# Encoder layer: gated convolution, windowed attention, top-4 mixture of experts, final norm

A Trainium2 kernel in raw Bass, and a series of changes to it. Each change is traced through the code, then its result is given.

The kernel normalises 512 tokens, runs a gated convolution branch and windowed attention, projects and adds the residual, then routes each token to four of 32 experts in blocks of 112 rows. Each expert block streams twelve weight pieces: SP loads them into a six-slot ring `w_raw`, ScalarE copies a float32r high part into `w_high`, and VectorE or GpSimd subtracts to leave the low part in `w_low`; both of the latter have four slots. TensorE multiplies high and low parts in three products per tile, while VectorE, ScalarE and GpSimd form the limited SwiGLU between the up and down projections. Every engine runs its own stream, ordered against the others by semaphores: `raw_piece`, `high_ready`, `low_dve`, `low_pool` and `piece_used` carry the weight ring, and `wait_low` picks the low-part semaphore and count for a piece. A last phase gathers the four expert rows of each token and applies the final norm.

## The inputs

The reference program's inputs, by name, type and shape:

~~~text
x: float32 [1, 512, 1024]
g_mix: float32 [1, 1024]
w_in: float32 [1, 1024, 2560]
b_in: float32 [1, 2560]
conv_w: float32 [1, 31, 512]
conv_b: float32 [1, 512]
ln_g: float32 [1, 512]
ln_b: float32 [1, 512]
rpb: float32 [1, 8, 15, 31]
w_out: float32 [1, 1024, 1024]
b_out: float32 [1, 1024]
g_ffn: float32 [1, 1024]
w_router: float32 [1, 1024, 32]
b_router: float32 [1, 32]
w_gate: float32 [1, 32, 1024, 1024]
b_gate: float32 [1, 32, 1024]
w_up: float32 [1, 32, 1024, 1024]
b_up: float32 [1, 32, 1024]
w_down: float32 [1, 32, 1024, 1024]
b_down: float32 [1, 32, 1024]
g_final: float32 [1024]
~~~

## The kernel

This version passes the check below. Parts that the changes do not touch are left out, as marked.

~~~python
import numpy as np
import concourse.bass as bass
from concourse import mybir
from contextlib import ExitStack
F32 = mybir.dt.float32
DBG=[]
F32R = mybir.dt.float32r
BF16 = mybir.dt.bfloat16
I32 = mybir.dt.int32
U32 = mybir.dt.uint32
ALU = mybir.AluOpType
ACT = mybir.ActivationFunctionType
AX = mybir.AxisListType
P = 128
SEQ, D_MODEL = 512, 1024
GRID_W, N_ROWS = 64, 8
QB = 16
NQ = GRID_W // QB
D_CONV, CONV_K = 512, 31
PAD = CONV_K // 2
HEADS, HEAD_DIM = 8, 64
WIN_H, WIN_W = 8, 16
N_EXPERTS, TOP_K, D_FF = 32, 4, 1024
EPS = 1e-5
SWIGLU_LIMIT, SWIGLU_ALPHA = 7.0, 1.702
NEG = 1e30
KD = D_MODEL // P
CC = D_CONV // P
HALF = D_MODEL // 2
RPB_H, RPB_W = 2 * WIN_H - 1, 2 * WIN_W - 1
RPB_PITCH = 64
RUN = WIN_H * RPB_PITCH
CAP = 112
EXTRA = (SEQ - 1) // CAP
MAX_OVERFLOW = (SEQ * TOP_K - 1) // CAP
N_BLOCKS = N_EXPERTS + MAX_OVERFLOW
COLS = N_BLOCKS + 2 - N_BLOCKS % 2
NJ = NQ * TOP_K
UNITS = 7
PIECES, PIECE = 12, 2048
RAW_RING, SPLIT_RING = 6, 4
AHEAD = SPLIT_RING - 1
POOL_PIECES = (11,)
DVE_PIECES = [i for i in range(PIECES) if i not in POOL_PIECES]
def encoder_kernel(nc, x, g_mix, w_in, b_in, conv_w, conv_b, ln_g, ln_b, rpb, w_out, b_out,
                   g_ffn, w_router, b_router, w_gate, b_gate, w_up, b_up, w_down, b_down,
                   g_final, out):
    ctx = ExitStack()
    with ctx:
        def sb(name, shape, dt=F32):
            return ctx.enter_context(nc.sbuf_tensor(name, shape, dt))
        def sem(name):
            return ctx.enter_context(nc.semaphore(name))
        rpb_pad = nc.dram_tensor("rpb_pad", [QB, HEADS * RPB_H + 1, RPB_PITCH], F32, kind="Internal").ap()
        xn2_rows = nc.dram_tensor("xn2_rows", [SEQ, D_MODEL], F32, kind="Internal").ap()
        y_rows = nc.dram_tensor("y_rows", [N_BLOCKS * CAP, D_MODEL], F32, kind="Internal").ap()
        free = [-(-nc.sbuf_base // 64) * 64]
        def area(name, shape, dt=F32):
            at = free[0]
            align = 32
            size = int(np.prod(shape[1:])) * (2 if dt == BF16 else 4)
            free[0] = at + -(-size // align) * align
            DBG.append((name, at, size))
            return nc.alloc_sbuf_tensor_at(name, shape, dt, offset=at), at
        def sb(name, shape, dt=F32):
            return area(name, shape, dt)[0]
        def over(name, at, word, shape, dt=F32R):
            return nc.alloc_sbuf_tensor_at(name, shape, dt, offset=at + 4 * word)
        h = sb("h", [P, NQ, D_MODEL])
        ring, ring_at = area("ring", [P, UNITS, KD * HALF])
        area_a, a_at = area("area_a", [P, 4096])
        area_q, q_at = area("area_q", [P, 2048])
        area_k, k_at = area("area_k", [P, 2048])
        area_v, v_at = area("area_v", [P, 2048])
        area_u, u_at = area("area_u", [P, CC * (SEQ + 2 * PAD)])
        area_m, m_at = area("area_m", [P, 4096])
        area_t, t_at = area("area_t", [P, HEADS * 384])
        w_high = over("w_high", ring_at, 0, [P, SPLIT_RING, PIECE])
        w_raw = over("w_raw", ring_at, 2 * 4096, [P, RAW_RING, PIECE], F32)
        w_low = over("w_low", ring_at, 5 * 4096, [P, SPLIT_RING, PIECE])
        bias_gu = over("bias_gu", a_at, 0, [P, D_MODEL])
        bias_d = over("bias_d", a_at, 1024, [P, D_MODEL])
        xT_high = over("xT_high", k_at, 0, [P, KD, CAP])
        xT_low = over("xT_low", k_at, 1024, [P, KD, CAP])
        hT_high = over("hT_high", m_at, 2048, [P, KD, CAP])
        hT_low = over("hT_low", m_at, 3072, [P, KD, CAP])
        pos_1h = over("pos_1h", t_at, 0, [P, NJ, CAP])
        blk_1h = over("blk_1h", t_at, NJ * CAP, [P, NJ, COLS])
        iota_i = over("iota_i", m_at, 1024, [P, 384], I32)
        iota_u = area_m[:, 1408:1792]
        before = area_m[:, 1792:1920]
        def unit(s):
            return ring[:, s, :].rearrange("p (k f) -> p k f", k=KD)
        xnT = area_a[:, :].rearrange("p (k t) -> p k t", k=KD)
        qT = area_q[:, :].rearrange("p (k t) -> p k t", k=4)
        kT = area_k[:, :].rearrange("p (k t) -> p k t", k=4)
        v_sb = area_v[:, :].rearrange("p (n f) -> p n f", n=NQ)
        u_pad = area_u[:, :].rearrange("p (c t) -> p c t", c=CC)
        mixedT = area_m[:, :].rearrange("p (k t) -> p k t", k=KD)
        xn_tile = area_q[:, :].rearrange("p (b d) -> p b d", b=2)
        gmix_row = area_k[:, 0:1024]
        bout_row = area_k[:, 1024:2048]
        zeros = ring[:, 6, 0:D_MODEL]
        sg = area_v[:, 0:1024].rearrange("p (b t) -> p b t", b=2)
        stage = area_m[:, 0:1024].rearrange("p (s q) -> p s q", s=8)
        raw_bias = area_m[:, 2048:3072].rearrange("p (b t) -> p b t", b=2)
        mask = area_m[:, 3072:3072 + 896]
        sq = area_u[:, 0:1024].rearrange("p (b t) -> p b t", b=2)
        ln_rs = area_u[:, 1024:1536]
        silu_sig = area_u[:, 1536:2048]
        convT_out = [area_u[:, 0:512], area_u[:, 512:1024], area_u[:, 1024:1536], area_a[:, 3584:4096]]
        T_mid = area_t[:, :].rearrange("p (h t) -> p h t", h=HEADS)
        T_edge = ring[:, 0, :].rearrange("p (h e t) -> p h e t", h=HEADS, e=2)
        S_sb = area_a[:, 0:1152].rearrange("p (b t) -> p b t", b=3)
        P_sb = area_a[:, 1152:2304].rearrange("p (b t) -> p b t", b=3)
        PT_sb = area_a[:, 2304:3072].rearrange("p (b t) -> p b t", b=2)
        O_sb = area_a[:, 3072:3584]
        wr = area_t[:, 2048:2304].rearrange("p (k e) -> p k e", k=KD)
        br_row = area_t[:, 2304:2336]
        xn2 = area_a[:, :].rearrange("p (n d) -> p n d", n=NQ)
        xn2T = [a[:, :].rearrange("p (b k t) -> p b k t", b=2, k=KD) for a in (area_q, area_k)]
        gffn_row = area_v[:, 0:1024]
        gfin_row = area_v[:, 1024:2048]
        xg = area_m[:, 0:1024]
        y_sb = area_m[:, 1024:2048]
        bias_stage = area_v[:, 0:1024]
        g_lim = area_t[0:CAP, 0:1024].rearrange("p (b f) -> p b f", b=2)
        g_silu = area_t[0:CAP, 1024:2048].rearrange("p (b f) -> p b f", b=2)
        u_lim = area_q[0:CAP, 0:1024].rearrange("p (b f) -> p b f", b=2)
        h_tok = area_q[0:CAP, 1024:2048].rearrange("p (b f) -> p b f", b=2)
        exp_1h = area_u[:, 0:512].rearrange("p (i e) -> p i e", i=NJ)
        picked = area_u[:, 512:1024].rearrange("p (i e) -> p i e", i=NJ)
        cmp = area_u[:, 1024:1024 + MAX_OVERFLOW * N_EXPERTS]
        junk_norm = [area_t[:, 0:1024], area_t[:, 1024:2048]]
        junk = area_t[:, 0:1024]
        y_tok = ring[:, :, :].rearrange("p s f -> p (s f)").rearrange("p (i d) -> p i d", d=D_MODEL)
        rpb_tile = area_t[0:HEADS * RPB_H + 1, 2048:2048 + RPB_PITCH]
        neg_max, row_max, row_sum = (area_u[:, 2048 + 32 * i:2080 + 32 * i] for i in range(3))
        late_at = NJ * (CAP + COLS)
        top_val = area_t[:, late_at:late_at + 32].rearrange("p (n j) -> p n j", n=NQ)
        top_idx = over("top_idx", t_at, late_at + 32, [P, NQ, 8], U32)
        chosen = over("chosen", t_at, late_at + 64, [P, NQ, N_EXPERTS], BF16)
        tok_tab = over("tok_tab", t_at, late_at + 128, [CAP, COLS], I32)
        gates = area_t[:, late_at + 128 + COLS:late_at + 144 + COLS].rearrange("p (n j) -> p n j", n=NQ)
        gate_neg, gate_sum = (area_t[:, late_at + 144 + COLS + NQ * i:late_at + 148 + COLS + NQ * i] for i in range(2))
        first_slot, pos_i, slot = (over(name, t_at, 2048 + NJ * i, [P, NJ], I32)
                                   for i, name in enumerate(("first_slot", "pos_i", "slot")))
        ovf_exp = over("ovf_exp", t_at, 2048 + 3 * NJ, [1, MAX_OVERFLOW], I32)
        e_idx, rank, first_j, extra_j, is_extra, blk, pos, tmp_j = (area_q[:, NJ * i:NJ * (i + 1)] for i in range(8))
        counts, n_extra, first_extra, ovf_exp_f = (area_q[:, 128 + 32 * i:160 + 32 * i] for i in range(4))
        ovf_exp_f = ovf_exp_f[0:1, 0:MAX_OVERFLOW]
        cum = area_q[:, 256:256 + 4 * N_EXPERTS].rearrange("p (b e) -> p b e", b=2)
        ident = sb("ident", [P, P])
        mean_w, mean_at = area("mean_w", [P, P])
        selector = over("selector", mean_at, 0, [P, CAP])
        is_expert = sb("is_expert", [P, N_EXPERTS])
        ones_b = sb("ones_b", [P, P], BF16)
        before_b = sb("before_b", [P, P], BF16)
        colT = sb("colT", [P, 32])
        convT = sb("convT", [P, P])
        logits = convT[:, :].rearrange("p (n e) -> p n e", n=NQ)
        bq = sb("bq", [P, 4])
        p_int = sb("p_int", [P, 3], I32)
        c_flt = sb("c_flt", [P, 2])
        win_lo = sb("win_lo", [P, 3])
        win_hi = sb("win_hi", [P, 3])
        iota_f = sb("iota_f", [P, 128])
        thresholds = sb("thresholds", [P, EXTRA])
        tok_id = sb("tok_id", [P, NQ])
        minus_half = sb("minus_half", [P, 1])
        eps_col = sb("eps_col", [P, 1])
        ss = sb("ss", [P, 3 * NQ])
        ms = sb("ms", [P, 3 * NQ])
        rstd = sb("rstd", [P, 3 * NQ])
        row_inv = sb("row_inv", [P, 32])
        tok_now = sb("tok_now", [CAP, 1], I32)
        n_ovf = sb("n_ovf", [1, 1], I32)
        bank = [ctx.enter_context(nc.psum_tensor(f"bank{i}", [P, 512], F32)) for i in range(8)]
# ... lines 179 to 282 left out
        def row_bcast(ap, n, offset=0):
            return bass.AP(ap.tensor, ap.offset + offset, [[0, P], [1, n]])
        def by_block(ap):
            return ap[0].rearrange("(r n c) d -> n r c d", r=N_ROWS, c=QB)
# ... lines 287 to 290 left out
        def piece_src(i, e):
            if i < 8:
                mat, half, ks = (wg_v, wu_v)[i // 2 % 2], i // 4, i % 2
                return mat[e, :, 4 * ks:4 * ks + 4, half * HALF:(half + 1) * HALF]
            return wd_v[e, :, 2 * (i - 8):2 * (i - 8) + 2, :]
        def wait_low(eng, b, i):
            if i in POOL_PIECES:
                eng.wait_ge(low_pool, len(POOL_PIECES) * b + POOL_PIECES.index(i) + 1)
            else:
                eng.wait_ge(low_dve, len(DVE_PIECES) * b + DVE_PIECES.index(i) + 1)
        def keys_of(n):
            return max(n - 1, 0), min(n + 2, NQ)
        def table_of(n, hd):
            if n == 0:
                return T_edge[:, hd, 0, :]
            if n == NQ - 1:
                return T_edge[:, hd, 1, :]
            return T_mid[:, hd, :]
        steps = [(n, hd) for n in range(NQ) for hd in range(HEADS)]
        NS = len(steps)
# ... lines 311 to 322 left out
            for pair in range(HEADS // 2):
                if pair:
                    sp.wait_ge(tables_ready, 6 * pair)
                for r in range(N_ROWS):
                    start = (2 * pair * RPB_H + WIN_H - 1 - r) * RPB_PITCH + QB - 1
                    src = bass.AP(rpb_pad.tensor, rpb_pad.offset + start,
                                  [[copy_size - 1, QB], [RPB_H * RPB_PITCH, 2], [1, RUN]])
                    sp.dma_start(raw_bias[r * QB:(r + 1) * QB, :, :], src).then_inc(raw_loaded, 16)
            spare = y_rows[N_EXPERTS * CAP:, :].rearrange("(p i) (j f) -> p (i j) f", p=CAP, f=D_MODEL)
            sp.wait_ge(zeros_ready, 1)
            sp.dma_start(spare, zeros[0:CAP].unsqueeze(1).to_broadcast([CAP, spare.shape[1], spare.shape[2]])).then_inc(y_stored, 16)
            sp.wait_ge(y_stored, 16)
            sp.dma_start(unit(6), wout_v[:, :, 0:HALF]).then_inc(wout_loaded, 16)
            sp.wait_ge(proj_done, 8)
            sp.dma_start(unit(1), wout_v[:, :, HALF:]).then_inc(wout_loaded, 16)
            def load(i, e):
                src = piece_src(i, e)
                dst = w_raw[:, i % RAW_RING, :].rearrange("p (k f) -> p k f", f=src.shape[2])
                sp.dma_start(dst, src).then_inc(raw_piece[i % RAW_RING], 16)
            for i in range(2):
                load(i, 0)
            for g, i in ((12, 2), (16, 4)):
                sp.wait_ge(proj_done, g)
                load(i, 0)
                load(i + 1, 0)
            for i in range(RAW_RING, PIECES):
                wait_low(sp, 0, i - RAW_RING)
                load(i, 0)
            def weights(b, e):
                for i in range(PIECES):
                    if i < RAW_RING:
                        wait_low(sp, b - 1, i + RAW_RING)
                    else:
                        wait_low(sp, b, i - RAW_RING)
                    load(i, e)
            with sp.Fori(1, N_EXPERTS) as b:
                weights(b, b)
            sp.wait_ge(overflow_ready, 2)
            trips = sp.value_load(n_ovf[0:1, 0:1], min_val=0, max_val=MAX_OVERFLOW)
            with sp.If(trips > 0):
                with sp.Fori(N_EXPERTS, trips + N_EXPERTS) as b:
                    e = sp.value_load(ovf_exp[0:1, bass.ds(b - N_EXPERTS, 1)], min_val=0, max_val=N_EXPERTS - 1)
                    weights(b, e)
            for n in range(NQ):
                sp.wait_ge(final_ready, n + 1)
                sp.dma_start(out_blocks[n], y_tok[:, n * TOP_K, :]).then_inc(out_stored, 16)
            sp.wait_ge(out_stored, 16 * NQ)
        @block.gpsimd
        def _(pool):
            g = nc.gpsimd
            g.memset(minus_half[:, :], -0.5).then_inc(consts_ready, 1)
            g.memset(ident[:, :], 0.0).then_inc(consts_ready, 1)
            g.memset(ones_b[:, :], 1.0).then_inc(consts_ready, 1)
            g.memset(before, 1.0).then_inc(consts_ready, 1)
            g.memset(mean_w[:, :], 1.0 / D_CONV).then_inc(consts_ready, 1)
            g.memset(eps_col[:, :], EPS).then_inc(consts_ready, 1)
            pool.wait_ge(consts_ready, 6)
            g.affine_select(out=ident[:, :], in_=ident[:, :], compare_op=ALU.not_equal, fill=1.0,
                            base=0, pattern=[[-1, P]], channel_multiplier=1).then_inc(consts_ready, 1)
            g.affine_select(out=before, in_=before, compare_op=ALU.is_gt, fill=0.0,
                            base=0, pattern=[[1, P]], channel_multiplier=-1).then_inc(consts_ready, 1)
            g.memset(zeros, 0.0).then_inc(zeros_ready, 1)
            g.memset(rpb_tile[:, :], 0.0).then_inc(rpb_zeroed, 1)
            g.iota(iota_i[:, :], [[QB, 3], [0, N_ROWS], [1, QB]], base=0, channel_multiplier=0).then_inc(iotas_ready, 1)
            pool.wait_ge(consts_ready, 8)
            g.tensor_copy(before_b[:, :], before).then_inc(consts_ready, 1)
            g.iota(p_int[:, 0:1], [[0, 1]], base=0, channel_multiplier=1).then_inc(iotas_ready, 1)
            g.iota(iota_f[:, :], [[1, 128]], base=0, channel_multiplier=0,
                   allow_small_or_imprecise_dtypes=True).then_inc(iotas_ready, 1)
            g.iota(tok_id[:, :], [[P, NQ]], base=0, channel_multiplier=1,
                   allow_small_or_imprecise_dtypes=True).then_inc(iotas_ready, 1)
            g.iota(thresholds[:, :], [[CAP, EXTRA]], base=CAP, channel_multiplier=0,
                   allow_small_or_imprecise_dtypes=True).then_inc(iotas_ready, 1)
            g.memset(area_u[:, :], 0.0).then_inc(upad_zeroed, 1)
            pool.wait_ge(rpb_zeroed, 1)
            pool.dma_start(rpb_tile[0:HEADS * RPB_H, QB:QB + RPB_W],
                           rpb[0].rearrange("h a b -> (h a) b")).then_inc(rpb_tile_loaded, 16)
            def rstd_of(i, ready):
                g.tensor_scalar(ms[:, i:i + 1], ss[:, i:i + 1], 1.0 / D_MODEL, EPS, ALU.mult, ALU.add).then_inc(ms_ready, 1)
                pool.wait_ge(ms_ready, i + 1)
                g.tensor_tensor(rstd[:, i:i + 1], ms[:, i:i + 1], minus_half[:, :], ALU.pow).then_inc(rstd_ready, 1)
            for n in range(NQ):
                pool.wait_ge(ss_ready, n + 1)
                rstd_of(n, ss_ready)
            pool.wait_ge(bout_loaded, 16)
            for n in range(NQ):
                pool.wait_ge(xn_ready, n + 1)
                g.tensor_tensor(h[:, n, :], h[:, n, :], bout_row, ALU.add).then_inc(xb_ready, 1)
            pool.wait_ge(mask_step, 13)
            for hd in range(HEADS):
                pool.wait_ge(raw_loaded, 16 * N_ROWS * (hd // 2 + 1))
                raw = raw_bias[:, hd % 2, :].rearrange("p (r w) -> p r w", r=N_ROWS)
                for kind, (dst, m0, m1, o) in enumerate(((T_mid[:, hd, :], 0, 3, 0), (T_edge[:, hd, 0, :], 1, 3, 384),
                                                         (T_edge[:, hd, 1, :], 0, 2, 640))):
                    w = (m1 - m0) * P
                    src = raw[:, :, m0 * QB:m1 * QB].rearrange("p r (m c) -> p m r c", c=QB)
                    g.tensor_tensor(dst.rearrange("p (m r c) -> p m r c", r=N_ROWS, c=QB), src,
                                    mask[:, o:o + w].rearrange("p (m r c) -> p m r c", r=N_ROWS, c=QB),
                                    ALU.add).then_inc(tables_ready, 1)
            for c in range(CC):
                pool.wait_ge(ln_rs_ready, 1)
                g.tensor_tensor(mixedT[:, c, :], mixedT[:, c, :], ln_rs, ALU.mult).then_inc(ln_scaled, 1)
            for c in range(CC):
                pool.wait_ge(silu_sig_ready, c + 1)
                g.tensor_scalar(mixedT[:, c, :], mixedT[:, c, :], colT[:, 24 + c:25 + c], colT[:, 28 + c:29 + c],
                                ALU.mult, ALU.add).then_inc(ln_affine, 1)
                pool.wait_ge(ln_affine, c + 1)
                natural = [a.rearrange("p (r n q) -> p n r q", n=NQ, q=QB) for a in (mixedT[:, c, :], silu_sig)]
                g.tensor_tensor(convT_out[c].rearrange("p (n r q) -> p n r q", n=NQ, q=QB), *natural, ALU.mult).then_inc(silu_ready, 1)
            for n in range(NQ):
                pool.wait_ge(ss2_ready, n + 1)
                rstd_of(NQ + n, ss2_ready)
            def gather(b):
                g.tensor_copy(tok_now[:, :], tok_tab[:, bass.ds(b, 1)])
                pool.drain()
                g.indirect_dma_start(out=xg[0:CAP, :], out_offset=None, in_=xn2_rows,
                                     in_offset=bass.IndirectOffsetOnAxis(ap=tok_now[:, 0:1], axis=0)).then_inc(xg_loaded, 16)
            pool.wait_ge(table_ready, 1)
            pool.wait_ge(xn2_stored, 16 * NQ)
            pool.wait_ge(wout_done, 2 * NQ)
            gather(0)
            def select(e):
                g.tensor_copy(selector[:, :], is_expert[:, bass.ds(e, 1)].to_broadcast([P, CAP])).then_inc(selector_ready, 1)
            def low_part(b, i):
                pool.wait_ge(high_ready, PIECES * b + i + 1)
                g.tensor_tensor(w_low[:, i % SPLIT_RING, :], w_raw[:, i % RAW_RING, :],
                                w_high[:, i % SPLIT_RING, :].bitcast(F32), ALU.subtract).then_inc(low_pool, 1)
            def silu(b, half):
                pool.wait_ge(g_sig_ready, 2 * b + half + 1)
                g.tensor_tensor(g_silu[:, half], g_lim[:, half], g_silu[:, half], ALU.mult).then_inc(g_silu_ready, 1)
            def pool_block(b, next_e=None):
                pool.wait_ge(xg_loaded, 16 * (b + 1))
                pool.wait_ge(xg_transposed, b + 1)
                gather(b + 1)
                silu(b, 0)
                for i in POOL_PIECES:
                    if i < 7:
                        low_part(b, i)
                silu(b, 1)
                for i in POOL_PIECES:
                    if i >= 7:
                        low_part(b, i)
                if next_e is not None:
                    pool.wait_ge(piece_used, PIECES * b + 9)
                    select(next_e)
            select(0)
            pool_block(0, 1)
            with pool.Fori(1, N_EXPERTS - 1) as b:
                pool_block(b, b + 1)
            pool_block(N_EXPERTS - 1)
            pool.wait_ge(overflow_ready, 2)
            trips = pool.value_load(n_ovf[0:1, 0:1], min_val=0, max_val=MAX_OVERFLOW)
            with pool.If(trips > 0):
                with pool.Fori(N_EXPERTS, trips + N_EXPERTS) as b:
                    e = pool.value_load(ovf_exp[0:1, bass.ds(b - N_EXPERTS, 1)], min_val=0, max_val=N_EXPERTS - 1)
                    pool.wait_ge(piece_used, PIECES * b)
                    select(e)
                    pool_block(b)
            pool.wait_ge(slot_ready, 1)
            pool.wait_ge(y_stored, 16 * (trips + N_EXPERTS + 1))
            g.tensor_tensor(slot[:, :], first_slot[:, :], pos_i[:, :], ALU.add).then_inc(slot_ready, 1)
            pool.wait_ge(slot_ready, 2)
            for i in range(NJ):
                g.indirect_dma_start(out=y_tok[:, i, :], out_offset=None, in_=y_rows,
                                     in_offset=bass.IndirectOffsetOnAxis(ap=slot[:, i:i + 1], axis=0)).then_inc(y_back[i // TOP_K], 16)
            for n in range(NQ):
                pool.wait_ge(ss3_ready, n + 1)
                rstd_of(2 * NQ + n, ss3_ready)
        @block.scalar
        def _(act):
            s = nc.scalar
            act.dma_start(gmix_row, row_bcast(g_mix, D_MODEL)).then_inc(rows_loaded, 16)
            act.dma_start(stage[0:20, 0, :], b_in[0].rearrange("(c p) -> c p", p=P)).then_inc(stage_loaded, 16)
            for i, vec in enumerate((conv_b, ln_g, ln_b)):
                act.dma_start(stage[20 + CC * i:20 + CC * (i + 1), 0, :],
                              vec[0].rearrange("(c p) -> c p", p=P)).then_inc(stage_loaded, 16)
            act.dma_start(stage[0:CONV_K * CC, 1, :],
                          conv_w[0].rearrange("k (c p) -> (k c) p", p=P)).then_inc(stage_loaded, 16)
            act.dma_start(bout_row, row_bcast(b_out, D_MODEL)).then_inc(bout_loaded, 16)
            def xnT_half(n):
                act.wait_ge(xn_transposed, 2 * n + 2)
                s.copy(xnT[:, 4:8, n * P:(n + 1) * P],
                       bank[4 + (2 * n + 1) % 4][:, :].rearrange("p (k t) -> p k t", k=4)).then_inc(xnT_act, 1)
            def pT_out(j):
                m0, m1 = keys_of(steps[j][0])
                w = (m1 - m0) * P
                act.wait_ge(p_transposed, j + 1)
                s.copy(PT_sb[:, 1, 0:w], bank[6][:, 0:w]).then_inc(pT_act, 1)
            for n in range(NQ):
                act.wait_ge(x_loaded[n], 16)
                if n:
                    act.wait_ge(ss_ready, n)
                s.activation(junk_norm[n % 2], h[:, n, :], ACT.Square, accum_out=ss[:, n:n + 1]).then_inc(ss_ready, 1)
            for n in range(NQ):
                xnT_half(n)
            act.wait_ge(cols_ready, 1)
            for c in range(CC):
                act.wait_ge(proj_done, 2 * c + 1)
                if c >= 2:
                    act.wait_ge(glu_ready, 4 * (c - 1))
                s.activation(sg[:, c % 2, :], bank[2 * c % 4][:, :], ACT.Sigmoid, bias=colT[:, 4 + c:5 + c]).then_inc(act_evac, 1)
            act.wait_ge(bq_ready, 1)
            for i in range(4):
                act.wait_ge(proj_done, 8 + i + 1)
                s.activation(qT[:, i, :], bank[i][:, :], ACT.Identity, bias=bq[:, i:i + 1], scale=HEAD_DIM ** -0.5).then_inc(act_evac, 1)
            act.wait_ge(xb_ready, NQ)
            for i in range(4):
                act.wait_ge(proj_done, 12 + i + 1)
                s.activation(kT[:, i, :], bank[i][:, :], ACT.Identity, bias=colT[:, 12 + i:13 + i]).then_inc(act_evac, 1)
            act.wait_ge(glu_ready, 16)
            for n in range(NQ):
                act.wait_ge(proj_done, 16 + n + 1)
                s.copy(v_sb[:, n, :], bank[n][:, :]).then_inc(act_evac, 1)
            for c in range(CC):
                act.wait_ge(centred, c + 1)
                if c >= 2:
                    act.wait_ge(var_part, c - 1)
                s.activation(sq[:, c % 2, :], mixedT[:, c, :], ACT.Square).then_inc(squared, 1)
            act.wait_ge(var_part, CC)
            s.activation(ln_rs, bank[5][:, :], ACT.Sqrt, bias=eps_col[:, :]).then_inc(std_ready, 1)
            for i in range(NS):
                n, hd = steps[i]
                m0, m1 = keys_of(n)
                w = (m1 - m0) * P
                act.wait_ge(neg_max_ready, i + 1)
                if i >= 3:
                    act.wait_ge(p_transposed, i - 2)
                s.activation(P_sb[:, i % 3, 0:w], S_sb[:, i % 3, 0:w], ACT.Exp, bias=neg_max[:, i:i + 1],
                             accum_out=row_sum[:, i:i + 1]).then_inc(exp_ready, 1)
                j = i - 2
                if j >= 1 and j % 2:
                    pT_out(j)
                if i == 8:
                    for c in range(CC):
                        act.wait_ge(ln_scaled, c + 1)
                        if c >= 1:
                            act.wait_ge(silu_ready, c)
                        s.activation(silu_sig, mixedT[:, c, :], ACT.Sigmoid, bias=colT[:, 28 + c:29 + c],
                                     scale=colT[:, 24 + c:25 + c]).then_inc(silu_sig_ready, 1)
            pT_out(NS - 1)
            act.wait_ge(pv_done, NS)
            act.dma_start(br_row, row_bcast(b_router, N_EXPERTS)).then_inc(router_loaded, 16)
            act.dma_start(wr[:, :, :], w_router[0].rearrange("(k p) e -> p k e", p=P)).then_inc(router_loaded, 16)
            act.dma_start(gffn_row, row_bcast(g_ffn, D_MODEL)).then_inc(norm_rows_loaded, 16)
            act.dma_start(gfin_row, row_bcast(g_final, D_MODEL)).then_inc(norm_rows_loaded, 16)
            def square2(n):
                act.wait_ge(h_ready, 2 * n + 2)
                if n:
                    act.wait_ge(ss2_ready, n)
                s.activation(junk, h[:, n, :], ACT.Square, accum_out=ss[:, NQ + n:NQ + n + 1]).then_inc(ss2_ready, 1)
            def xn2T_half(n):
                act.wait_ge(xn2_ready, n + 1)
                act.dma_start(xn2_rows[n * P:(n + 1) * P, :], xn2[:, n, :]).then_inc(xn2_stored, 16)
                act.wait_ge(xn2_transposed, 2 * n + 2)
                s.copy(xn2T[n // 2][:, n % 2, 4:8, :],
                       bank[4 + (2 * n + 1) % 3][:, :].rearrange("p (k t) -> p k t", k=4)).then_inc(xn2T_act, 1)
            square2(0)
            square2(1)
            xn2T_half(0)
            square2(2)
            xn2T_half(1)
            square2(3)
            xn2T_half(2)
            xn2T_half(3)
            def high_part(b, i, first=False):
                act.wait_ge(raw_piece[i % RAW_RING], 16 * (2 * b + i // RAW_RING + 1))
                if not (first and i <= AHEAD):
                    act.wait_ge(piece_used, PIECES * b + i - AHEAD)
                s.copy(w_high[:, i % SPLIT_RING, :], w_raw[:, i % RAW_RING, :]).then_inc(high_ready, 1)
            act.wait_ge(wout_done, 2 * NQ)
            for i in range(AHEAD):
                high_part(0, i, first=True)
            for n in range(NQ):
                act.wait_ge(top_ready, n + 1)
                s.mul(gate_neg[:, n:n + 1], top_val[:, n, 0:1], -1.0).then_inc(gate_exp, 1)
                act.wait_ge(gate_exp, 2 * n + 1)
                s.activation(gates[:, n, :], top_val[:, n, 0:TOP_K], ACT.Exp, bias=gate_neg[:, n:n + 1],
# ... lines 600 to 611 left out
            def rows_out(b):
                for half in range(2):
                    s.copy(y_sb[0:CAP, half * HALF:(half + 1) * HALF], bank[4 + half][0:CAP, :]).then_inc(y_ready, 1)
                act.wait_ge(y_ready, 2 * b + 2)
                act.dma_start(y_rows[bass.ds(b * CAP, CAP), :], y_sb[0:CAP, :]).then_inc(y_stored, 16)
            def sigmoid(b, half):
                act.wait_ge(g_limited, 2 * b + half + 1)
                s.activation(g_silu[:, half], g_lim[:, half], ACT.Sigmoid, scale=SWIGLU_ALPHA).then_inc(g_sig_ready, 1)
            def four(ap, half):
                return ap[:, 4 * half:4 * half + 4, :]
            def out_of(i):
                return bank[i][:, 0:4 * CAP].rearrange("p (k t) -> p k t", k=4)
            def hT_high_part(b, half):
                act.wait_ge(h_transposed, 2 * b + half + 1)
                s.copy(four(hT_high, half), out_of(6 + half)).then_inc(hT_high_ready, 1)
            def xT_high_part(b, half):
                act.wait_ge(xg_transposed, b + 1)
                s.copy(four(xT_high, half), out_of(6 + half)).then_inc(xT_high_ready, 1)
# ... lines 630 to 670 left out
        def _(dve):
# ... lines 672 to 733 left out
            def scores(i):
                n, hd = steps[i]
                m0, m1 = keys_of(n)
                w = (m1 - m0) * P
                dve.wait_ge(qk_done, i + 1)
                if i >= 3:
                    dve.wait_ge(exp_ready, i - 2)
                v.tensor_tensor_reduce(out=S_sb[:, i % 3, 0:w], in0=bank[i % 3][:, 0:w], in1=table_of(n, hd),
                                       scale=1.0, scalar=-3.0e38, op0=ALU.add, op1=ALU.max,
                                       accum_out=row_max[:, i:i + 1]).then_inc(s_ready, 1)
                dve.wait_ge(s_ready, i + 1)
                v.tensor_scalar(neg_max[:, i:i + 1], row_max[:, i:i + 1], -1.0, None, ALU.mult).then_inc(neg_max_ready, 1)
# ... lines 746 to 773 left out
            def residual(n):
                for half in range(2):
                    dve.wait_ge(wout_done, 2 * n + half + 1)
                    v.tensor_tensor(h[:, n, half * HALF:(half + 1) * HALF], h[:, n, half * HALF:(half + 1) * HALF],
                                    bank[(2 * n + half) % 4][:, :], ALU.add).then_inc(h_ready, 1)
            def norm2(n):
                dve.wait_ge(rstd_ready, NQ + n + 1)
                v.scalar_tensor_tensor(xn2[:, n, :], h[:, n, :], rstd[:, NQ + n:NQ + n + 1], gffn_row,
                                       ALU.mult, ALU.mult).then_inc(xn2_ready, 1)
                dve.wait_ge(xn2_transposed, 2 * n + 1)
                v.tensor_copy(xn2T[n // 2][:, n % 2, 0:4, :],
                              bank[4 + 2 * n % 3][:, :].rearrange("p (k t) -> p k t", k=4)).then_inc(xn2T_dve, 1)
            def top(n):
                dve.wait_ge(logits_done, n + 1)
                v.tensor_tensor(logits[:, n, :], bank[7][:, n * 32:(n + 1) * 32], br_row, ALU.add).then_inc(logits_ready, 1)
                dve.wait_ge(logits_ready, n + 1)
                v.max(top_val[:, n, :], logits[:, n, :]).then_inc(top_ready, 1)
                dve.wait_ge(top_ready, n + 1)
                v.max_index(top_idx[:, n, :], top_val[:, n, :], logits[:, n, :]).then_inc(route_step, 1)
# ... lines 793 to 805 left out
            top(3)
            def low_part(b, i):
                if i in DVE_PIECES:
                    dve.wait_ge(high_ready, PIECES * b + i + 1)
                    v.tensor_tensor(w_low[:, i % SPLIT_RING, :], w_raw[:, i % RAW_RING, :],
                                    w_high[:, i % SPLIT_RING, :].bitcast(F32), ALU.subtract).then_inc(low_dve, 1)
            n_steps = [NQ]
            def then(ins):
                n_steps[0] += 1
                ins.then_inc(route_step, 1)
                dve.wait_ge(route_step, n_steps[0])
            def wide(ap, n):
                return ap.unsqueeze(2).to_broadcast([ap.shape[0], ap.shape[1], n])
            def across(ap, n):
                return ap.unsqueeze(1).to_broadcast([ap.shape[0], n, ap.shape[1]])
# ... lines 821 to 826 left out
            for i in range(AHEAD):
                low_part(0, i)
            dve.wait_ge(rank_done, 1)
            then(v.tensor_copy(counts[:, :], bank[0][:, NQ * 32:NQ * 32 + 32]))
# ... lines 831 to 879 left out
            def four(ap, half):
                return ap[:, 4 * half:4 * half + 4, :]
            def out_of(i):
                return bank[i][:, 0:4 * CAP].rearrange("p (k t) -> p k t", k=4)
            def xT_low_part(b, half):
                dve.wait_ge(xT_high_ready, 2 * b + half + 1)
                v.tensor_tensor(four(xT_low, half), out_of(6 + half), four(xT_high, half).bitcast(F32), ALU.subtract).then_inc(xT_low_ready, 1)
            def hT_low_part(b, half):
                dve.wait_ge(hT_high_ready, 2 * b + half + 1)
                v.tensor_tensor(four(hT_low, half), out_of(6 + half), four(hT_high, half).bitcast(F32), ALU.subtract).then_inc(hT_low_ready, 1)
            def limit_gate(b, half):
                dve.wait_ge(piece_used, PIECES * b + 4 * half + 2)
                v.tensor_scalar(g_lim[:, half], bank[2 * half][0:CAP, :], SWIGLU_LIMIT, None, ALU.min).then_inc(g_limited, 1)
            def hidden(b, half):
                dve.wait_ge(piece_used, PIECES * b + 4 * half + 4)
                v.tensor_scalar(u_lim[:, half], bank[2 * half + 1][0:CAP, :], SWIGLU_LIMIT, -SWIGLU_LIMIT,
                                ALU.min, ALU.max).then_inc(u_limited, 1)
                dve.wait_ge(u_limited, 2 * b + half + 1)
                dve.wait_ge(g_silu_ready, 2 * b + half + 1)
                v.scalar_tensor_tensor(h_tok[:, half], u_lim[:, half], 1.0, g_silu[:, half], ALU.add, ALU.mult).then_inc(h_tok_ready, 1)
            def dve_block(b, has_next=True):
                for i in range(PIECES):
# ... lines 902 to 909 left out
                    if i + AHEAD < PIECES:
                        low_part(b, i + AHEAD)
                    elif has_next:
                        low_part(b + 1, i + AHEAD - PIECES)
                    if i == 6:
                        hT_low_part(b, 0)
# ... lines 916 to 924 left out
            with dve.If(trips > 0):
                with dve.Fori(N_EXPERTS, trips + N_EXPERTS) as b:
                    for i in range(AHEAD):
                        low_part(b, i)
                    dve_block(b, has_next=False)
            dve.wait_ge(gates_ready, 1)
# ... lines 931 to 990 left out
            def qk(i):
                n, hd = steps[i]
                m0, m1 = keys_of(n)
                p0 = (hd % 2) * HEAD_DIM
                if i >= 3:
                    pe.wait_ge(s_ready, i - 2)
                t.matmul(bank[i % 3][:, 0:(m1 - m0) * P], qT[p0:p0 + HEAD_DIM, hd // 2, n * P:(n + 1) * P],
                         kT[p0:p0 + HEAD_DIM, hd // 2, m0 * P:m1 * P], start=True, stop=True).then_inc(qk_done, 1)
            def transpose_p(i):
                m0, m1 = keys_of(steps[i][0])
                pe.wait_ge(exp_ready, i + 1)
                if i >= 2:
                    pe.wait_ge(pT_act if i % 2 else pT_dve, i // 2)
                for m in range(m1 - m0):
                    last = t.transpose(bank[6 if i % 2 else 3][:, m * P:(m + 1) * P], P_sb[:, i % 3, m * P:(m + 1) * P], ident[:, :])
                last.then_inc(p_transposed, 1)
            def pv(i):
                n, hd = steps[i]
                m0, m1 = keys_of(n)
                pe.wait_ge(pT_act if i % 2 else pT_dve, i // 2 + 1)
                if hd == 0 and n >= 2:
                    pe.wait_ge(o_ready, n - 1)
                for m in range(m0, m1):
                    last = t.matmul(bank[7 if n % 2 == 0 else 4][:, hd * HEAD_DIM:(hd + 1) * HEAD_DIM],
                                    PT_sb[:, i % 2, (m - m0) * P:(m - m0 + 1) * P],
                                    v_sb[:, m, hd * HEAD_DIM:(hd + 1) * HEAD_DIM], start=(m == m0), stop=(m == m1 - 1))
                last.then_inc(pv_done, 1)
            def transpose_o(n):
                pe.wait_ge(o_ready, n + 1)
                if n:
                    pe.wait_ge(oT_ready, n)
                for c in range(4):
                    last = t.transpose(bank[5][:, c * P:(c + 1) * P], O_sb[:, c * P:(c + 1) * P], ident[:, :])
                last.then_inc(o_transposed, 1)
# ... lines 1025 to 1094 left out
            def transpose_x(b):
                pe.wait_ge(xg_loaded, 16 * (b + 1))
                for k in range(KD):
                    last = t.transpose(bank[6 + k // 4][:, (k % 4) * CAP:(k % 4 + 1) * CAP], xg[0:CAP, k * P:(k + 1) * P],
                                       ident[0:CAP, 0:CAP])
                last.then_inc(xg_transposed, 1)
            def transpose_h(b, half):
                pe.wait_ge(h_tok_ready, 2 * b + half + 1)
                for c in range(4):
                    last = t.transpose(bank[6 + half][:, c * CAP:(c + 1) * CAP], h_tok[:, half, c * P:(c + 1) * P],
                                       ident[0:CAP, 0:CAP])
                last.then_inc(h_transposed, 1)
            def three(to, high, low, w, at, k, stop):
                hi, lo = (x[:, w, at:at + HALF] for x in (w_high, w_low))
                t.matmul(to, high[:, k, :], hi, start=False, stop=False)
                t.matmul(to, high[:, k, :], lo, start=False, stop=False)
                return t.matmul(to, low[:, k, :], hi, start=False, stop=stop)
# ... lines 1112 to 1155 left out
_INS = ['x', 'g_mix', 'w_in', 'b_in', 'conv_w', 'conv_b', 'ln_g', 'ln_b', 'rpb', 'w_out', 'b_out', 'g_ffn',
        'w_router', 'b_router', 'w_gate', 'b_gate', 'w_up', 'b_up', 'w_down', 'b_down', 'g_final']
def kernel(**inputs):
# ... lines 1159 to 1164 left out
    for name in _INS:
        a = _np.ascontiguousarray(inputs[name])
        arrays[f"in_{name}"] = a
        args.append(nc.dram_tensor(f"in_{name}", a.shape, _mybir.dt.from_np(a.dtype), kind="ExternalInput").ap())
    args.append(nc.dram_tensor("out_0", (1, SEQ, D_MODEL), F32, kind="ExternalOutput").ap())
# ... lines 1170 to 1173 left out
~~~

## The check

Each version is built for the chip and then run in the instruction-level simulator with its race detector on. The run must end, and the outputs must be finite and agree with the reference within bounds. A version can fail by a data race (a PSUM bank conflict among them), a semaphore race, a deadlock, NaN or inf, wrong values, a read of memory that it has not written, or a refusal by the build. The simulator fills memory that was never written with NaN and refuses most reads of bytes that still belong to an earlier tile.

## Change 1, to the kernel above

~~~diff
--- before.py
+++ after.py
@@ -40,7 +40,7 @@
 PIECES, PIECE = 12, 2048
 RAW_RING, SPLIT_RING = 6, 4
 AHEAD = SPLIT_RING - 1
-POOL_PIECES = (11,)
+POOL_PIECES = (5, 11)
 DVE_PIECES = [i for i in range(PIECES) if i not in POOL_PIECES]
 def encoder_kernel(nc, x, g_mix, w_in, b_in, conv_w, conv_b, ln_g, ln_b, rpb, w_out, b_out,
                    g_ffn, w_router, b_router, w_gate, b_gate, w_up, b_up, w_down, b_down,
@@ -455,13 +455,9 @@
                 pool.wait_ge(xg_transposed, b + 1)
                 gather(b + 1)
                 silu(b, 0)
-                for i in POOL_PIECES:
-                    if i < 7:
-                        low_part(b, i)
+                low_part(b, 5)
                 silu(b, 1)
-                for i in POOL_PIECES:
-                    if i >= 7:
-                        low_part(b, i)
+                low_part(b, 11)
                 if next_e is not None:
                     pool.wait_ge(piece_used, PIECES * b + 9)
                     select(next_e)
~~~

The change adds piece 5 to `POOL_PIECES`, moving its low-part subtraction from VectorE to GpSimd, and replaces the two filtered loops in `pool_block` with direct calls `low_part(b, 5)` and `low_part(b, 11)`. Two things are to be checked: whether `wait_low` derives `low_pool` and `low_dve` counts matching each engine's increments, and whether `low_part(b, 5)`, placed between the `silu` calls, closes no cycle of waits.

GpSimd issues `low_part(b, 5)` and `low_part(b, 11)`, two increments of `low_pool` a block. VectorE's `low_part` skips both through `if i in DVE_PIECES`, which leaves ten of `low_dve`. `wait_low` asks for `low_pool` 2b + 1 on piece 5, 2b + 2 on piece 11, and `low_dve` 10b + 6 on piece 6, whose index is 5. The Trainium skill's page "GPSIMD Engine Reference" says a core starts the next instruction once its share of the last is done, and completion needs all eight cores. Piece 5's increment therefore comes first, and the counts match.

`silu(b, 0)` waits for `g_sig_ready` 2b + 1, which rests on `limit_gate(b, 0)` and `piece_used` 12b + 2. `low_part(b, 5)` waits for `high_ready` 12b + 6, and `high_part(b, 5)` also waits for `piece_used` 12b + 2. Pieces 0 and 1 meet both. `silu(b, 1)` rests on `piece_used` 12b + 6, the first count that includes piece 5, and it stands behind piece 5's subtraction. `low_part(b, 11)` rests on 12b + 8. None of these counts asks for a piece that GpSimd subtracts later, so none of them closes a circle.

Verdict: it passes the check.

Result: the version passed the check.

## Change 2, to the kernel above

~~~diff
--- before.py
+++ after.py
@@ -40,7 +40,7 @@
 PIECES, PIECE = 12, 2048
 RAW_RING, SPLIT_RING = 6, 4
 AHEAD = SPLIT_RING - 1
-POOL_PIECES = (11,)
+POOL_PIECES = ()
 DVE_PIECES = [i for i in range(PIECES) if i not in POOL_PIECES]
 def encoder_kernel(nc, x, g_mix, w_in, b_in, conv_w, conv_b, ln_g, ln_b, rpb, w_out, b_out,
                    g_ffn, w_router, b_router, w_gate, b_gate, w_up, b_up, w_down, b_down,
~~~

The change empties `POOL_PIECES`, so piece 11's low-part subtraction moves from GpSimd to VectorE and both filtered loops in `pool_block` issue nothing. Two things are to be checked: whether every `wait_low` on piece 11 maps to a `low_dve` count that VectorE reaches in order, and whether GpSimd, without its `high_ready` wait, still overwrites `xg` and `selector` only after their readers finish.

With no piece in `POOL_PIECES`, `wait_low` always asks for `low_dve` 12b + i + 1. VectorE subtracts pieces 0 to 2 ahead; `dve_block` then issues pieces 3 to 11 at i = 0 to 8 and the next block's first three at i = 9 to 11, so twelve increments come in piece order. The Trainium skill's page "PSUM — Partial Sum Buffer" calls VectorE's queue strict FIFO. Piece 11 rests on `piece_used` 12b + 8, less than the 12b + 9 behind the next call, `low_part(b + 1, 0)`. SP reloads slot 5 for the next block's piece 5 at `low_dve` 12b + 12, when piece 11 is done.

`xg` is read by `transpose_x(b)`, whose last transpose posts `xg_transposed`. `pool_block` waits for b + 1 of it, and for `xg_loaded` 16(b + 1), directly before `gather(b + 1)`. `select(next_e)` has its own wait on `piece_used` 12b + 9, and overflow blocks wait for 12b. The departed wait, `high_ready` 12b + 12, asked, through `high_part(b, 11)`, for `piece_used` 12b + 8, less than `select` itself waits for, so neither overwrite relied on it.

Verdict: it passes the check.

Result: the version passed the check.

## Change 3, on top of change 2

~~~diff
--- before.py
+++ after.py
@@ -40,7 +40,7 @@
 PIECES, PIECE = 12, 2048
 RAW_RING, SPLIT_RING = 6, 4
 AHEAD = SPLIT_RING - 1
-POOL_PIECES = ()
+POOL_PIECES = (8,)
 DVE_PIECES = [i for i in range(PIECES) if i not in POOL_PIECES]
 def encoder_kernel(nc, x, g_mix, w_in, b_in, conv_w, conv_b, ln_g, ln_b, rpb, w_out, b_out,
                    g_ffn, w_router, b_router, w_gate, b_gate, w_up, b_up, w_down, b_down,
~~~

The change sets `POOL_PIECES` to `(8,)`, so GpSimd computes piece 8's low part after `silu(b, 1)` and VectorE computes the other eleven. Two things are to be checked: whether `low_part(b, 8)` can run before anything that `silu(b, 1)` or its `high_ready` wait depends on needs piece 8, and whether `wait_low` guards piece 8's `w_raw` and `w_low` slots with the right `low_pool` count.

8 fails `i < 7` and passes `i >= 7`, so GpSimd issues `silu(b, 0)`, `silu(b, 1)`, then `low_part(b, 8)`. `silu(b, 1)` waits for `g_sig_ready` 2b + 2, which rests on `limit_gate(b, 1)` and `piece_used` 12b + 6, pieces 0 to 5. The subtraction waits for `high_ready` 12b + 9, and `high_part(b, 8)` waits for `piece_used` 12b + 5. Neither count includes piece 8. The first GpSimd wait that does, `piece_used` 12b + 9 ahead of `select(next_e)`, stands behind the subtraction, so it cannot block it.

Piece 8 is index 0 of one, so `wait_low` asks for `low_pool` b + 1, the one increment of each block so far. Its `w_raw` slot is 8 % 6 = 2, which SP refills with the next block's piece 2 after `wait_low(sp, b - 1, i + RAW_RING)`, with b now the new block: exactly that count. Its `w_low` slot is 0, last held by piece 4; `piece_used` 12b + 5 covers piece 4. The slot's next writer, piece 0 of block b + 1, follows a high part held until `piece_used` 12b + 9, which covers piece 8.

Verdict: it passes the check.

Result: the version passed the check.

## Change 4, on top of change 1

~~~diff
--- before.py
+++ after.py
@@ -40,7 +40,7 @@
 PIECES, PIECE = 12, 2048
 RAW_RING, SPLIT_RING = 6, 4
 AHEAD = SPLIT_RING - 1
-POOL_PIECES = (5, 11)
+POOL_PIECES = ()
 DVE_PIECES = [i for i in range(PIECES) if i not in POOL_PIECES]
 def encoder_kernel(nc, x, g_mix, w_in, b_in, conv_w, conv_b, ln_g, ln_b, rpb, w_out, b_out,
                    g_ffn, w_router, b_router, w_gate, b_gate, w_up, b_up, w_down, b_down,
~~~

The change empties `POOL_PIECES`, which puts all twelve pieces in `DVE_PIECES`, and leaves the direct calls `low_part(b, 5)` and `low_part(b, 11)` in `pool_block` as they are. Two things are to be checked: whether every write of a `w_low` slot is ordered against that slot's other accesses, and whether `wait_low` holds each `w_raw` reload until every engine reading that slot has finished.

`DVE_PIECES` now holds 5, so VectorE issues `low_part(b, 5)` at i = 2 of `dve_block`, where i + `AHEAD` is 5. GpSimd issues the same subtraction through the direct call in `pool_block`. Both write `w_low[:, i % SPLIT_RING, :]` at slot 1, and in block 0 both wait for `high_ready` 6. VectorE posts its completion on `low_dve`, and GpSimd waits on no count of that semaphore. Its waits `g_sig_ready` 1 and `high_ready` 6 both rest on `piece_used` 2, which asks for pieces 0 and 1. Once high part 5 exists, two engines write the same bytes of slot 1 with nothing between them.

The second place is broken too. `wait_low(sp, 0, 5)` asks for `low_dve` 6, VectorE's copy only, so SP may load piece 11 into `w_raw` slot 5 while GpSimd still reads it. The write pair is met first: one count of `high_ready` releases both subtractions, while the reload is held until VectorE's has completed. The slot 1 writes are a data race.

Verdict: it fails with a data race.

Result: the version failed with a data race.

~~~text
RaceCondition: Single-core race (core 0)
WRITE(w_low_60) without proper synchronization with prior op WRITE(w_low_60) which is DVE instruction #374, but this WRITE is only synchronized with DVE instructions through #373.
Prior Instruction I-1949 : DVE TensorTensor wait:S[high_ready]>=6 out=[dt.float32r@w_low_60_set+2048:[[8192, 128], [1, 2048]]] in=[dt.float32@w_raw_59_set+10240:[[12288, 128], [1, 2048]], dt.float32@w_high_58_set+2048:[[8192, 128], [1, 2048]]] op=AluOpType.subtract  update:S[low_dve]++1
Current Instruction I-544 :  PL TensorTensor wait:S[high_ready]>=6 out=[dt.float32r@w_low_60_set+2048:[[8192, 128], [1, 2048]]] in=[dt.float32@w_raw_59_set+10240:[[12288, 128], [1, 2048]], dt.float32@w_high_58_set+2048:[[8192, 128], [1, 2048]]] op=AluOpType.subtract  update:S[low_pool]++1
~~~

## Change 5, to the kernel above

~~~diff
--- before.py
+++ after.py
@@ -40,7 +40,7 @@
 PIECES, PIECE = 12, 2048
 RAW_RING, SPLIT_RING = 6, 4
 AHEAD = SPLIT_RING - 1
-POOL_PIECES = (11,)
+POOL_PIECES = (5, 11)
 DVE_PIECES = [i for i in range(PIECES) if i not in POOL_PIECES]
 def encoder_kernel(nc, x, g_mix, w_in, b_in, conv_w, conv_b, ln_g, ln_b, rpb, w_out, b_out,
                    g_ffn, w_router, b_router, w_gate, b_gate, w_up, b_up, w_down, b_down,
~~~

The change adds piece 5 to `POOL_PIECES`, so the existing loops in `pool_block` issue piece 5's low part after `silu(b, 0)` and piece 11's after `silu(b, 1)`. Two things are to be checked: whether piece 5's `high_ready` wait can be met without `silu(b, 1)` having run, and whether `low_pool` and `low_dve` counts in `wait_low` match two and ten increments per block.

The first loop in `pool_block` keeps 5 and the second keeps 11, so GpSimd runs `silu(b, 0)`, `low_part(b, 5)`, `silu(b, 1)`, `low_part(b, 11)`. Piece 5 waits for `high_ready` 12b + 6; `high_part(b, 5)` needs `raw_piece[5]` at 16(2b + 1) and `piece_used` 12b + 2, that is pieces 0 and 1; `silu(b, 0)`, ahead of it, rests on `limit_gate(b, 0)` and the same count. `silu(b, 1)` needs `g_sig_ready` 2b + 2, behind `limit_gate(b, 1)` and `piece_used` 12b + 6, six pieces. So `silu(b, 1)` depends on piece 5, and piece 5 asks nothing of `silu(b, 1)`.

GpSimd posts two `low_pool` increments a block, and `wait_low` asks for 2b + 1 on piece 5 and 2b + 2 on piece 11. Piece 11's cannot come first: its raw data goes into slot 5 only after `wait_low(sp, b, i - RAW_RING)` has seen `low_pool` 2b + 1. The next block's piece 5 reloads that slot at 2b + 2, when both are done. VectorE's `low_part` passes over 5 and 11, leaving ten `low_dve` increments; piece 10 has index 9 and asks for 10b + 10. All the counts agree.

Verdict: it passes the check.

Result: the version passed the check.
